# A change to a kernel

A Trainium2 kernel in raw Bass. Each change is traced through the code before it is run; then its result is given, and at the end why.

## The inputs

From the reference program:

~~~python
D_MODEL = 2048
BATCH = 1
SEQ = 256
DEPTH = 1
CHUNK = 64
N_META = 16
Q_BLOCK = 128
N_BRANCH = 2
BRANCH_WIDTH = D_MODEL // 2
HD_A = 128
H_A = BRANCH_WIDTH // HD_A
KV_A = H_A // 2
ROT_A = HD_A // 4
H_IDX = D_MODEL // 128
D_IDX = 64
ROT_IDX = D_IDX // 4
TOPK_MAX = 256
DK_B = 128
H_B = BRANCH_WIDTH // DK_B
DV_B = BRANCH_WIDTH // H_B
ROPE_THETA = 500000.0
EPS = 1e-6
SPLIT_SIZES = (H_A * HD_A, KV_A * HD_A, KV_A * HD_A, BRANCH_WIDTH,
               H_IDX * D_IDX, D_IDX, H_IDX,
               H_B * DK_B, H_B * DK_B, H_B * DV_B, BRANCH_WIDTH,
               N_BRANCH * D_MODEL)
N_IN = sum(SPLIT_SIZES)
GRID_W = 64
HEAD_DIM = 128
N_Q_HEADS = 8
N_KV_HEADS = 2
Q_PER_KV = N_Q_HEADS // N_KV_HEADS
ATTN_W = N_Q_HEADS * HEAD_DIM
KV_W = N_KV_HEADS * HEAD_DIM
ROPE_THETA_2 = 10000.0
HYENA_W = D_MODEL - ATTN_W
HYENA_GROUPS = 8
HYENA_ORDER = 2
SHORT_TAPS = 3
FILTER_EMB = 33
FILTER_HIDDEN = 64
DECAY_TARGET = 1e-2
FAST_DECAY_PCT = 0.3
def setup_inputs(seed=0):
    out = dict(first_inputs(seed))
    for name, value in second_inputs(seed + 1).items():
        if name != "x":
            out[name + "_2"] = value
    return out
def setup_inputs(seed=0):
    import zlib
    import numpy as np
    out = dict(_drawn_inputs(seed))
    spreads = {}
    factors = {'hgrn_lb_logits': 8.0,
     'norm_g': 3.246,
     'q_norm_g': 8.0,
     'k_norm_g': 8.0,
     'idx_k_norm_g': 5.973,
     'hgrn_out_norm_g': 17.35,
     'b_gate_2': 64.0,
     'hy_conv_b_2': 52.792,
     'flt_b1_2': 64.0,
     'flt_b2_2': 64.0,
     'flt_b3_2': 64.0,
     'flt_freq_2': 64.0,
     'q_norm_g_2': 37.091,
     'k_norm_g_2': 28.661,
     'mix_norm_g_2': 2.901,
     'flt_w1_2': 8.0,
     'flt_w2_2': 8.0,
     'flt_w3_2': 8.0,
     'flt_w4_2': 8.0,
     'ffn_norm_g_2': 8.0}
    for name, (base, spread) in spreads.items():
        noise = np.random.default_rng([zlib.crc32(name.encode()), seed]).standard_normal(out[name].shape)
        drawn = base * np.exp(spread * noise) if base else spread * noise
        out[name] = __import__('jax').numpy.asarray(drawn.astype(out[name].dtype))
    for name, factor in factors.items():
        out[name] = (out[name] * factor).astype(out[name].dtype)
    return out
~~~

## The kernel

This version passes the check below. Parts that the changes do not touch are left out, as marked.

~~~python
import math
from contextlib import ExitStack
import numpy as np
import concourse.bass as bass
from concourse import mybir
F32 = mybir.dt.float32
F32R = mybir.dt.float32r
I32 = mybir.dt.int32
ALU = mybir.AluOpType
ACT = mybir.ActivationFunctionType
AX_X = mybir.AxisListType.X
P = 128
D = 2048
T = 256
NT = T // P
# ... lines 16 to 18 left out
KT = D // P
W = 512
EPS = 1e-6
BW = D // 2
BKT = BW // P
HA, KVA, HD = 8, 4, 128
HI, DI = 16, 64
# ... lines 26 to 31 left out
LEVELS = 7
# ... lines 33 to 37 left out
FEATS, HID = 33, 64
# ... lines 39 to 46 left out
def hybrid_layers(nc, a, out):
    ctx = ExitStack()
    with ctx:
        base = 4224
        spot = [base]
        def at(name, shape, dt, offset):
            return nc.alloc_sbuf_tensor_at(name, shape, dt, offset=offset)
        def place(name, shape, dt=F32):
            t = at(name, shape, dt, spot[0])
            spot[0] += -(-4 * int(np.prod(shape[1:])) // 32) * 32
# ... lines 57 to 60 left out
        h_at = spot[0]
        h_hi = place("h_hi", [P, KT, TM], F32R)
        h_lo = place("h_lo", [P, KT, TM], F32R)
        x1_at = spot[0]
# ... lines 65 to 76 left out
        rope_am = place("rope_am", [META, 2, ROT_A // 2])
        rope_i = place("rope_i", [P, NT + 1, 2, ROT_I // 2])
        rope_2 = place("rope_2", [P, NT, 2, 2, 32])
        masks_at = spot[0]
        masks = place("masks", [P, LEVELS + 1, P], I32)
        ones = place("ones", [P, 1])
        ms = place("ms", [P, 16])
        rt = place("rt", [P, 16])
        rs = place("rs", [P, 16])
        nw = place("nw", [P, 16])
        rx = place("rx", [P, 4])
        sm = place("sm", [P, 3, 4])
        lb = place("lb", [P, 3, HB])
        feat_sum = place("feat_sum", [P, P])
        w1_hi = place("w1_hi", [P, FEATS + 1], F32R)
        w1_lo = place("w1_lo", [P, FEATS])
        inv_norm = place("inv_norm", [P, BKT])
        top8 = place("top8", [P, 8])
        stage_g = place("stage_g", [P, P])
        vec_g = place("vec_g", [P, 32])
        rsb = place("rsb", [P, TM])
        rope_q = place("rope_q", [P, NT, 4, ROT_A // 2])
        rope_k = place("rope_k", [P, NT, 4, ROT_A // 2])
        rope_km = place("rope_km", [META, 4, ROT_A // 2])
        rsq = place("rsq", [P, 2, NT, 4])
        gcol = place("gcol", [P, 1])
        LINE, PHASE = 256, 64
        d0 = spot[0] + (PHASE - spot[0]) % LINE
        KB = 1024
        y0 = d0 + 56 * KB
# ... lines 107 to 116 stand in the diff
        mg = at("mg", [P, KT, META], F32, y0 + 20 * KB)
        kwt = at("kwt", [DI + HI, TM], F32, y0 + 15 * KB)
        sqj = at("sqj", [P, P], F32, y0 + 31 * KB + 512)
        xt = at("xt", [P, NT, D], F32, d0)
        xm = at("xm", [META, D], F32, d0 + 16 * KB)
        junk = at("junk", [P, D], F32, d0 + 32 * KB)
        stage_a = at("stage_a", [96, P], F32, d0 + 40 * KB)
        stage_b = at("stage_b", [74, P], F32, d0 + 41 * KB)
        stage_c = at("stage_c", [37, P], F32, d0 + 42 * KB)
        z = at("z", [P, NT, D], F32, d0)
        sq = at("sq", [P, W], F32, x1_at + 13 * KB)
        v = at("v", [P, len(KEYS), KVA * HD], F32, d0 + 16 * KB)
        fbt = at("fbt", [P, HB, TM], F32, d0 + 21 * KB + 512)
        ib = at("ib", [P, NT, BW], F32, d0 + 30 * KB)
        ibm = at("ibm", [META, BW], F32, d0 + 38 * KB)
        FM_SLOTS = 3
        ibt = at("ibt", [P, FM_SLOTS, TM], F32, d0 + 42 * KB)
        kvt = at("kvt", [P, FM_SLOTS, TM], F32, d0 + 34 * KB)
        dg = at("dg", [P, TM], F32, d0 + 31 * KB)
        onesq = at("onesq", [P, P], F32, d0 + 33 * KB)
        qb = at("qb", [P, NT, BW], F32, d0 + 46 * KB)
        qa = at("qa", [P, NT, HA * HD], F32, d0 + 22 * KB)
        oa = at("oa", [P, NT, HA * HD], F32, d0 + 22 * KB)
# ... lines 140 to 145 left out
        a0 = y0
# ... lines 147 to 149 left out
        kit = at("kit", [P, TM], F32, a0 + 22 * KB)
        wi = at("wi", [P, NT, HI], F32, a0 + 24 * KB + 512)
        s0 = a0 + 24 * KB + 640
        score = at("score", [P, NT, TM], F32, s0)
        relu = at("relu", [P, 2, 2 * TM], F32, s0 + 2176)
        logit = at("logit", [P, 2, TM], F32, s0 + 2176)
        silu_a = at("silu_a", [P, BW], F32, a0 + 18 * KB)
        prob = at("prob", [P, 2, TM], F32, s0 + 2 * 2176)
        pt = at("pt", [P, 2, 3, P], F32, a0 + 14 * KB)
        g0 = a0
        forget = at("forget", [P, 4, TM], F32, g0)
        back = at("back", [P, 4, TM], F32, g0 + 4352)
        hkey = at("hkey", [P, 4, TM], F32, g0 + 2 * 4352)
        hq = at("hq", [P, 4, T], F32, g0 + 3 * 4352)
        ql = at("ql", [P, 4, T], F32, g0 + 3 * 4352 + 4096)
        kl = at("kl", [P, 4, T], F32, g0 + 3 * 4352 + 2 * 4096)
        attn = at("attn", [P, NT, 4, P], F32, g0 + 3 * 4352 + 3 * 4096)
        state = at("state", [P, 4, P], F32, g0 + 3 * 4352 + 4 * 4096)
        klm = at("klm", [P, 4, META], F32, g0 + 3 * 4352 + 4 * 4096 + 2048)
        kd = at("kd", [P, 4, P], F32, d0 + 16 * KB)
        kdm = at("kdm", [META, 4, P], F32, d0 + 18 * KB)
        merged = at("merged", [P, NT, D], F32, d0 + 22 * KB)
        sg = at("sg", [P, 2, NT, W], F32, d0 + 38 * KB)
# ... lines 173 to 179 stand in the diff
        f_m = at("f_m", [P, P], F32, d0 + 1024)
        f_r = at("f_r", [P, P], F32, d0 + 1536)
        f_h = at("f_h", [P, P], F32, d0 + 2048)
        f_w2 = at("f_w2", [P, P], F32, d0 + 2560)
        f_w3 = at("f_w3", [P, P], F32, d0 + 3072)
        f_w4 = at("f_w4", [P, 2 * BW], F32, d0 + 4 * KB)
        decay = at("decay", [P, NT, BW], F32, d0 + 12 * KB)
        taps = at("taps", [P, 2, NT, BW], F32, d0 + 20 * KB)
        absd = at("absd", [P, 2, NT, BW], F32, d0 + 36 * KB)
        t_cos = at("t_cos", [P, 2, P], F32, d0 + 76 * KB)
        t_sin = at("t_sin", [P, 2, P], F32, d0 + 78 * KB)
        i_cos = at("i_cos", [P, 2, P], F32, d0 + 56 * KB)
        i_sin = at("i_sin", [P, 2, P], F32, d0 + 58 * KB)
        even = at("even", [P, W], F32, d0 + 88 * KB)
        zx = at("zx", [P, 2, 2, W], F32, d0 + 40 * KB)
        ut = at("ut", [P, 3 * BKT, T], F32, h_at)
        qt2 = at("qt2", [P, HQ2, T], F32, h_at)
# ... lines 197 to 203 stand in the diff
        kt2 = at("kt2", [P, HKV2, T], F32, d0 + 44 * KB)
# ... lines 205 to 211 stand in the diff
        ya_lo = at("ya_lo", [P, BKT, T], F32R, f_at + 24 * KB)
        yh = at("yh", [P, 2, 2, BKT // 2, T], F32R, d0 + 60 * KB)
        merged2 = at("merged2", [P, KT, T], F32, h_at)
# ... lines 215 to 225 stand in the diff
        rest = at("rest", [P, 3, P], F32, x1_at + 6144)
        part = at("part", [P, 3, P], F32, x1_at + 7680)
        names = ["total", "shift", "lost", "lost2"]
        gp = {n: at(n, [P, P], F32, x1_at + 9216 + 512 * i) for i, n in enumerate(names)}
        ps = [ctx.enter_context(nc.psum_tensor(f"ps{i}", [P, W], F32)) for i in range(8)]
        def sem(name):
            return ctx.enter_context(nc.semaphore(name))
        consts_in = sem("consts_in")
        later_in = sem("later_in")
        stages_in = sem("stages_in")
        squared = sem("squared")
        rs_ready = sem("rs_ready")
        turn_lo = sem("turn_lo")
        turn_hi = sem("turn_hi")
        turn_done = sem("turn_done")
        kw_stage = sem("kw_stage")
        kw_in = sem("kw_in")
        first_in = sem("first_in")
        x_in = [sem(f"x_in{c}") for c in range(4)]
        meta_in = sem("meta_in")
        meta_stage = sem("meta_stage")
        raw_first = sem("raw_first")
        first_hi = sem("first_hi")
# ... lines 249 to 270 left out
        dve_step = sem("dve_step")
# ... lines 272 to 324 left out
        gate_biased = sem("gate_biased")
# ... lines 326 to 425 left out
        H_BANK = [2 + k % 6 for k in range(KT)]
# ... lines 427 to 450 left out
        assert HG_AT[0] >= ZB_AT + 4 and TOP_AT[1] + 8 < ATT_AT + 2 * HA and HG_END[1] + 10 <= 8 * Q_P1
# ... lines 452 to 462 left out
        QT2_AT = [17, 25]
        KT2_AT = 33
        ATT2_AT = 36
        ATT2_BANK = [2, 5, 6]
        U_AT = [8 * (3 + v // 2) + 4 * (v % 2) + 3 + FM_KEEP for v in range(12)]
        ROW2_AT = 8
        Z_AT = U_AT[7] + 3
        ZT_AT = Z_AT + 2
        ZT_BANK = [7, 6, 2, 5]
        ZS_AT = [67, 68, 75, 79]
        ZS_BANK = [(2, 5), (6, 7), (2, 5), (2, 5)]
        ZX_AT = [70, 71, 79, 82]
        ZP_AT = [[72, 73, 75, 76, 77, 78], [85, 86, 87, 89, 90, 91]]
        YH_AT = [79, 80, 93, 95]
        N_STREAM2 = 8 * (Q_OUT2 - Q_PROJ2)
        O1, S2, O2, FF = 8 * Q_OUT1, 8 * Q_PROJ2, 8 * Q_OUT2, 8 * Q_FFN
        TURNS = [
            [(O1 - 8, 0), (O1 - 7, 1), (O1 - 5, 0), (O1 - 4, 1), (O1 - 3, 3), (O1 - 2, 4), (O1 + 3, 3), (O1 + 3, 4)],
            [(O1 + 21, 2), (O1 + 24, 2), (O1 + 27, 2), (O1 + 29, 5), (O1 + 30, 2), (O1 + 31, 6), (S2 + 3, 6), (S2 + 3, 7)],
            [(O2 - 14, 0), (O2 - 13, 0), (O2 - 12, 0), (O2 - 11, 0), (O2 - 8, 0), (O2 - 6, 0), (O2 - 1, 0), (O2 + 1, 0)],
            [(O2 + 11, 6), (O2 + 12, 7), (O2 + 19, 6), (O2 + 20, 7), (O2 + 27, 6), (O2 + 28, 7), (FF + 1, 2), (FF + 1, 7)],
        ]
        STAT2_AT = [S2 + 6, FF + 6]
# ... lines 486 to 494 stand in the diff
                return x.rearrange("p i (k s n) -> p i k s n", s=2, n=n)[:, :, :, which, :]
            return x.rearrange("p (k s n) -> p k s n", s=2, n=n)[:, :, which, :]
        def unit_heads_before(u):
            return sum(len(heads) for _b, heads in IDX_UNITS[:u])
        def tile_rows(w, r0, rows, cols):
            return w[r0:r0 + rows, cols].rearrange("(k p) n -> p k n", p=P)
        @block.sync
        def _(sp):
            def load_x(c):
                cols = slice(c * W, (c + 1) * W)
                for b in range(NT):
                    sp.dma_start(xt[:, b, cols], a["x"][0][b * P:(b + 1) * P, cols]).then_inc(x_in[c], 16)
            def load_unit(q, s, src, width=W, first=False):
                if not first:
                    sp.wait_ge(split_lo, 8 * q + 2 * s - 6)
                dst = raw[:, s, :, 0:width]
                if len(src.shape) == 2:
                    dst = dst.rearrange("p k n -> p (k n)")
                sp.dma_start(dst, src).then_inc(raw_in[s], 16)
            def load_cols(q, w, cols, width=W, first=False):
                for s in range(4):
                    load_unit(q, s, tile_rows(w, s * W, W, cols), width, first)
            def load_branches(q, w0, w1, cols):
                for s in range(4):
                    load_unit(q, s, tile_rows((w0, w1)[s // 2], (s % 2) * W, W, cols))
            first_cols = slice(CHUNKS[0][0], CHUNKS[0][0] + W)
# ... lines 521 to 529 left out
            sp.dma_start(kw_raw[:, :, :], tile_rows(w_in, 0, D, slice(C_KI, C_KI + DI + HI))).then_inc(kw_in, 16)
            def load_halves(q, w, c0):
                for s in range(4):
                    sp.wait_ge(split_lo, 8 * q + 2 * s - 6)
                    sp.dma_start(raw[:, s, :, :].rearrange("p k (e n) -> p (k e) n", e=2),
                                 tile_rows(w, (s % 2) * BW, BW, slice(c0 + (s // 2) * T, c0 + (s // 2) * T + T))
                                 ).then_inc(raw_in[s], 16)
            for q, (c0, width, m) in enumerate(CHUNKS):
                if m:
                    load_halves(q, w_in, c0)
                elif q:
                    load_cols(q, w_in, slice(c0, c0 + width), width)
            for j in range(3):
                load_branches(Q_P1 + j, w_branch[0], w_branch[1], slice(j * W, (j + 1) * W))
            for i in range(2):
                load_cols(Q_P1 + 3 + i, w_in, slice(C_GATES + 3 * W + i * D, C_GATES + 4 * W + i * D))
            load_branches(Q_P1 + 5, w_branch[0], w_branch[1], slice(3 * W, 4 * W))
            sp.wait_ge(sg_used, 4)
            sp.dma_start(x1[:, :, :], a["x"][0].rearrange("(b p) d -> p b d", p=P)).then_inc(x1_in, 16)
            for j in range(4):
                load_cols(Q_OUT1 + j, w_out, slice(j * W, (j + 1) * W))
            def load_gates(c):
                load_halves(GATE_QUAD[c], a["w_in_2"][0], GATES2[c])
            def load_branches2(j):
                for s in range(4):
# ... lines 555 to 557 left out
                    sp.dma_start(raw[:, s, :, :].rearrange("p k (e n) -> p (k e) n", e=2),
                                 tile_rows(w, 0, BW, slice(c0, c0 + T))).then_inc(raw_in[s], 16)
            for n in range(N_U):
# ... lines 561 to 563 left out
                load_cols(Q_PROJ2 + n, a["w_in_2"][0], slice(CHUNKS2[n], CHUNKS2[n] + W))
# ... lines 565 to 572 left out
            for j in range(4):
                load_cols(Q_OUT2 + j, a["w_out_2"][0], slice(j * W, (j + 1) * W))
# ... lines 575 to 584 left out
            for s in range(4):
                q = Q_DOWN + FKT // 4 - 1
                sp.wait_ge(split_lo, 8 * q + 2 * s - 6)
                sp.dma_start(raw[:, s, :, :].rearrange("p (k e) n -> p k (e n)", e=2),
                             tile_rows(a["w_ffn_down_2"][0], D_FF - 4 * P + (s % 2) * 2 * P, 2 * P,
                                       slice((s // 2) * BW, (s // 2) * BW + BW))).then_inc(raw_in[s], 16)
# ... lines 591 to 597 left out
        def _(pool):
# ... lines 599 to 635 left out
            assert len(later_loads) == N_LATER
            assert len(const_loads) == N_CONSTS and len(stage_loads) == N_STAGES
# ... lines 638 to 685 left out
            for half in range(2):
                rows = slice(HID * half, HID * half + HID)
                pool.dma_start(f_w2[rows, rows], a["flt_w2_2"][0]).then_inc(fw_in, 16)
                pool.dma_start(f_w3[rows, rows], a["flt_w3_2"][0]).then_inc(fw_in, 16)
            for half in range(2):
                rows = slice(HID * half, HID * half + HID)
                pool.dma_start(f_w4[rows, :], a["flt_w4_2"][0]).then_inc(late_in, 16)
# ... lines 693 to 699 left out
        def _(act):
# ... lines 701 to 793 left out
            def keep_units(g):
                for n in FM_BACK:
                    c0 = CHUNKS[n][0]
                    for u in range(4):
                        if g == 8 * n + 3 + 4 * (u // 2) + FM_COPY + 2 * (u % 2):
                            act.wait_ge(fm_turned, fm_turn(n, u) + 1)
                            first = C_IB if c0 >= C_IB else c0
                            cols = slice(c0 - first + u * P, c0 - first + (u + 1) * P)
# ... lines 802 to 810 left out
            def keep_bank(dst, bank, rows=P, func=ACT.Copy, c0=0):
                return act.activation(dst, ps[bank][0:rows, c0:c0 + int(np.prod(dst.shape[1:]))], func)
# ... lines 813 to 836 left out
            def attention_step(g):
                for b in range(3):
                    if g == KA_AT + 1 + b:
                        act.wait_ge(rs_ready, n_roots[0])
                        for h in range(KVA):
                            cols = slice(h * HD, (h + 1) * HD)
# ... lines 843 to 927 left out
            def branch_step(g):
                if 2 <= g < KT // 2:
# ... lines 930 to 968 left out
            def keep_y_hi(g):
                for i, (at_slot, bank) in enumerate(YT):
                    if g == at_slot + 2:
                        act.wait_ge(y_turned, i + 1)
                        keep_bank(y_hi[:, i // 4, 2 * (i % 4):2 * (i % 4) + 2, :].rearrange("p k t -> p (k t)"),
# ... lines 974 to 1073 left out
            def hyena_step(g):
# ... lines 1075 to 1093 left out
                if 0 <= w < 4:
                    act.wait_ge(z_turned, 4)
                    for i in (2 * w, 2 * w + 1):
                        act.activation(ut[:, 2 * BKT + i, :], ut[:, 2 * BKT + i, :], ACT.Copy,
# ... lines 1098 to 1109 left out
            for n in range(Q_OUT2 - Q_PROJ2):
                for h in range(8):
# ... lines 1112 to 1118 left out
                    if h == 2 and Q_PROJ2 + n - 1 in GATE_QUAD:
# ... lines 1120 to 1122 left out
                        for f in range(4):
                            gate = sg2[:, (c // 2) % 2, c % 2, f // 2, (f % 2) * T:(f % 2 + 1) * T]
# ... lines 1125 to 1133 left out
            def sigmoid_gate(n):
                act.wait_ge(g_kept, n + 1)
                act.activation(hact[:, :, :], gact[:, :, :], ACT.Sigmoid).then_inc(g_sig, 1)
# ... lines 1137 to 1148 left out
            def round_hid(k, par, first):
                if not first:
                    act.wait_ge(half_done, 8 * (Q_DOWN + k - 1))
                act.activation(st_hi[:, par, :, :], hid[:, bass.ds(k * 4, 4), :], ACT.Copy).then_inc(hs_hi, 1)
# ... lines 1153 to 1173 left out
        def _(dve):
# ... lines 1175 to 1224 left out
            dve.tensor_copy(vec_a[:, 0:KT], ps[1][:, 0:KT]).then_inc(vec_kept, 1)
# ... lines 1226 to 1404 left out
            def hgrn_step(g, half):
# ... lines 1406 to 1430 left out
                if e >= 8 and r == 0 and lev <= LEVELS:
                    if half == 0 and lev == 0:
                        dve.wait_ge(later_in, 16 * N_LATER)
                    for c in range(NT):
                        dve.wait_ge(level_prod, 2 * (L0 + lev) + c + 1)
                        if lev:
                            n = 2 ** (lev - 1)
                            rows = P // 2 if lev == LEVELS else P
                            ins = dve.copy_predicated(
                                half_blocks(attn[0:rows, c, :, :], lev),
                                half_blocks(masks[0:rows, lev, :], lev).unsqueeze(1).broadcast_to(
                                    [rows, 4, P // 2 // n, n]),
                                ps[6 + c][0:rows, 0:2 * P].rearrange("p (h k n) -> p h k n", h=4, n=n))
# ... lines 1444 to 1488 left out
                if e == 9:
                    dve.wait_ge(squared, (3 + half + 1) * NT)
                    rstd(P, 8, HD)
                    for c in range(NT):
                        for i in range(4):
                            cols = slice((h0 + i) * HD, (h0 + i + 1) * HD)
# ... lines 1495 to 1498 left out
            def branch_step(g):
                if 2 <= g < KT // 2:
                    for k in (2 * g, 2 * g + 1):
                        keep_h_lo(k)
                if g == META_AT + 2:
                    dve.wait_ge(meta_stage, 1)
                    dve.tensor_tensor(mg[:, :, :], ps[2][:, 0:KT * META].rearrange("p (k t) -> p k t", t=META),
                                      vec_a[:, 0:KT].unsqueeze(2).broadcast_to([P, KT, META]),
# ... lines 1507 to 1515 left out
                if g == VEC_AT + 2:
                    for i, (bank, c0, dst, first, n) in enumerate(((6, 0, vec_a, KT, 96), (7, 0, vec_b, 0, 74),
# ... lines 1518 to 1586 left out
            def keep_y_lo(g):
                for i, (at_slot, bank) in enumerate(YT):
                    if g == at_slot + 2:
                        dve.wait_ge(y_hi_kept, i + 1)
                        part = slice(2 * (i % 4), 2 * (i % 4) + 2)
                        dve.tensor_tensor(y_lo[:, i // 4, part, :].rearrange("p k t -> p (k t)"), ps[bank][:, :],
                                          y_hi[:, i // 4, part, :].rearrange("p k t -> p (k t)").bitcast(F32),
# ... lines 1594 to 1634 left out
            def filter_step(g):
# ... lines 1636 to 1691 left out
                if g == SPEC_AT + 1:
                    dve.wait_ge(f_norm, 1)
                    dve.reciprocal(inv_norm[:, :], ps[2][:, 0:BKT]).then_inc(inv_kept, 1)
# ... lines 1695 to 1745 left out
            def attention2_step(g):
# ... lines 1747 to 1775 left out
                if r == 0 and 0 <= i < 8:
                    c = slice(2 * (i % 2), 2 * (i % 2) + 2)
# ... lines 1778 to 1782 left out
                if r == 0 and 0 <= i < 8:
                    c = slice(2 * (i % 2), 2 * (i % 2) + 2)
# ... lines 1785 to 1790 left out
            def hyena_step(g):
# ... lines 1792 to 1821 left out
                if g == Z_AT:
                    dve.wait_ge(u_conv, 16)
                    dve.tensor_tensor(ut[:, 2 * BKT:, :], ut[:, 2 * BKT:, :], ut[:, BKT:2 * BKT, :],
# ... lines 1825 to 1860 left out
                for r in range(4):
                    if g == YH_AT[r] + 4:
# ... lines 1863 to 1868 left out
                        for x in range(2):
                            i = 2 * r + x
                            cols = slice(x * T, (x + 1) * T)
                            dve.scalar_tensor_tensor(tmp[:, cols].rearrange("p (n s) -> p s n", s=2),
                                                     ps[6 + r % 2][:, cols].rearrange("p (s n) -> p s n", s=2),
                                                     inv_norm[:, i:i + 1],
                                                     ut[:, 2 * BKT + i, :].rearrange("p (n s) -> p s n", s=2),
# ... lines 1876 to 1884 left out
            def gate_half(q, half):
# ... lines 1886 to 1889 left out
                for x in range(2):
                    ins = dve.tensor_tensor(sg2[:, (c // 2) % 2, c % 2, half, x * T:(x + 1) * T],
                                            ps[3 * (1 - half) + x][:, 0:T], rsb[:, 0:T], ALU.mult)
                ins.then_inc(gate_biased, 1)
            def branch_half(q, i, half):
# ... lines 1895 to 1899 left out
                for x in range(2):
                    dst = mt2[:, 2 * half + x, :] if i else merged2[:, 4 * j + 2 * half + x, :]
                    ins = dve.tensor_tensor(dst, ps[((2, 5), (6, 7))[half][x]][:, 0:T],
                                            sg2[:, j % 2, i, half, x * T:(x + 1) * T], ALU.mult)
# ... lines 1904 to 1934 left out
            def scale_gate(n):
                dve.wait_ge(half_done, 8 * (Q_FFN + 2 * n) + 8)
                for x in range(4):
                    ins = dve.tensor_tensor(gact[:, x, :], ps[FF_BANKS[0][x]][:, 0:T], rsb[:, 0:T], ALU.mult)
                ins.then_inc(g_kept, 1)
            def gate_product(n):
                dve.wait_ge(g_sig, n + 1)
                dve.tensor_tensor(gact[:, :, :], gact[:, :, :], hact[:, :, :], ALU.mult).then_inc(g_prod, 1)
                dve.wait_ge(g_prod, 2 * n + 1)
                dve.tensor_tensor(gact[:, :, :], gact[:, :, :], rsb[:, 0:T].unsqueeze(1).broadcast_to([P, 4, T]),
                                  ALU.mult).then_inc(g_prod, 1)
            def up_product(n):
                dve.wait_ge(half_done, 8 * (Q_FFN + 1 + 2 * n) + 8)
                dve.wait_ge(g_prod, 2 * n + 2)
                for x in range(4):
                    ins = dve.tensor_tensor(hid[:, bass.ds(n * 4 + x, 1), :].rearrange("p k t -> p (k t)"),
                                            ps[FF_BANKS[1][x]][:, 0:T], gact[:, x, :], ALU.mult)
                ins.then_inc(hid_ready, 1)
                dve.wait_ge(hid_ready, n + 1)
            def ffn(n, first, second=False, last=False):
# ... lines 1955 to 1963 left out
                for h in range(8):
                    split_half(Q_FFN + 1 + 2 * n, h)
                    if first and h == 0:
                        dve.memset(onesq2[:, :], 1.0)
                        for b in range(NT):
                            ins = dve.tensor_scalar(dg2[:, b * P:(b + 1) * P], ident[:, :], rx[:, b:b + 1], None, ALU.mult)
# ... lines 1970 to 1980 left out
            def rest_hid(k, par):
                dve.wait_ge(hs_hi, k + 1)
                dve.tensor_tensor(st_lo[:, par, :, :], hid[:, bass.ds(k * 4, 4), :],
                                  st_hi[:, par, :, :].bitcast(F32), ALU.subtract).then_inc(hs_lo, 1)
# ... lines 1985 to 2014 left out
        def _(pe):
# ... lines 2016 to 2038 left out
                    for w, (at_slot, bank) in enumerate(TURNS[e]):
                        if g == at_slot and e != 2:
                            if e % 2 == 0:
                                pe.wait_ge(br_kept, 4 * (e // 2) + w // 2 + 1)
                            else:
                                pe.wait_ge(x1_ready, 4 * (e // 2) + w // 2 + 1)
                            if e == 0:
                                pe.wait_ge(gate_sig, 2 if w >= 4 else 1)
                            if e == 1:
                                pe.wait_ge(inv_kept, 1)
                                if w >= 3:
                                    pe.wait_ge(f_done, 4)
                            if e == 3:
                                pe.wait_ge(br_half, 16)
                            held = [v for v in range(w) if TURNS[e][v][1] == bank]
                            if held:
                                pe.wait_ge(turn_lo, 8 * e + held[-1] + 1)
                            for x in range(2):
                                for b in range(NT):
                                    c = (2 * w + x) * P
                                    ins = pe.transpose(ps[bank][:, x * T + b * P:x * T + (b + 1) * P],
                                                       src[:, b, c:c + P], ident[:, :])
                            ins.then_inc(turn_done, 1)
            def turned(e, h):
# ... lines 2063 to 2069 stand in the diff
                    if new is not None:
                        turned(new, h)
                    if fresh:
                        pe.wait_ge(y_lo_kept, max(h + 1, 2))
                    first_step = isinstance(q, int) and q == 0 and h == 0
                    if isinstance(q, int) and q == 0 and h:
                        pe.wait_ge(h_lo_kept, 2 * h + 2)
                    if first_step:
                        for e in range(2):
                            pe.wait_ge(h_lo_kept, e + 1)
                            pe.wait_ge((first_lo, split_lo)[e], 1)
                            for i, dst in enumerate(dsts):
                                ins = product(dst, left(e, i), w_hi[:, 0, e, 0:width], w_lo[:, 0, e, 0:width],
                                              e == 0, False)
                    else:
                        pe.wait_ge(split_hi, 8 * q + h + 1)
                        for e in range(2):
                            k = 2 * x + e
                            for i, dst in enumerate(dsts):
                                by_high(dst, left(k, i), w_hi[:, h % 4, e, 0:width], k == 0)
                        pe.wait_ge(split_lo, 8 * q + h + 1)
                        for e in range(2):
                            k = 2 * x + e
                            for i, dst in enumerate(dsts):
# ... lines 2094 to 2102 left out
            def chunk_fm(q, step):
                for h in range(8):
# ... lines 2105 to 2111 left out
                    by_tile(q, h, 4 * (h % 4), h_moving, [ps[3 * half + x][:, 0:TM] for x in range(2)], KT - 1)
# ... lines 2113 to 2115 left out
                for n in FM_BACK:
                    c0 = CHUNKS[n][0]
                    for u in range(4):
                        if g == 8 * n + 3 + 4 * (u // 2) + FM_TURN + 2 * (u % 2):
                            t = fm_turn(n, u)
                            pe.wait_ge(fm_kept, fm_unit(n, u) + 1)
                            pe.wait_ge(ki_kept, 1)
                            if t:
                                pe.wait_ge(fm_back, t)
                            if c0 == C_IB and u == 0:
                                pe.wait_ge(o_kept, NT * HA)
                            src = (ibt if c0 >= C_IB else kvt)[:, t % FM_SLOTS, :]
                            if c0 == C_VA:
                                for b, (k, n_k) in enumerate(KEYS):
                                    ins = pe.transpose(ps[2][0:n_k, b * P:(b + 1) * P], src[:, k:k + n_k], ident[:, :])
                                ins.then_inc(fm_turned, 1)
                                continue
                            pe.transpose(ps[2][0:META, 0:P], src[:, 0:META], ident[:, :])
                            for b in range(NT):
                                ins = pe.transpose(ps[2][:, (b + 1) * P:(b + 2) * P],
                                                   src[:, META + b * P:META + (b + 1) * P], ident[:, :])
                            ins.then_inc(fm_turned, 1)
            def h_tile(k, i):
                cols = slice(0, META) if i == 2 else slice(META + i * P, META + (i + 1) * P)
# ... lines 2140 to 2146 stand in the diff
            def turn_h(k):
                if k % 4 == 0:
                    pe.wait_ge(x_in[k // 4], 16 * NT)
                if k >= 6:
                    pe.wait_ge(h_lo_kept, k - 6 + 1)
                bank = ps[H_BANK[k]]
                for b in range(NT):
                    ins = pe.transpose(bank[:, b * P:(b + 1) * P], xt[:, b, k * P:(k + 1) * P], ident[:, :])
                ins.then_inc(h_turned, 1)
            pe.wait_ge(warm_ready, 1)
            warm(2)
            pe.wait_ge(first_in, 16 * N_FIRST)
            pe.transpose(ps[1][:, 0:KT], stage_a[0:KT, :], ident[0:KT, 0:KT]).then_inc(vec_turned, 1)
            warm(1, T)
            for k in range(4):
                turn_h(k)
            warm(1)
            warm(1, T)
            def attention_step(g):
                if g == KIT_AT:
                    pe.wait_ge(ki_ready, 1)
                    pe.transpose(ps[2][:, 0:META], ki2[0:META, NT, :, :].rearrange("p c d -> p (c d)"),
                                 ident[0:META, 0:META])
                    for b in range(NT):
# ... lines 2171 to 2184 left out
                if 0 <= u < len(IDX_UNITS) and u % 2 == 0:
# ... lines 2186 to 2192 left out
                    for x in range(len(heads)):
                        for e in range(2):
                            h = IDX_UNITS[u + e][1][x]
                            rows = slice(e * DI, e * DI + DI)
                            ins = pe.matmul(ps[6 + e][:, x * nk:(x + 1) * nk], qit[rows, h // 2, b * P:(b + 1) * P],
                                            kit[rows, 0:nk], start=True, stop=True)
# ... lines 2199 to 2227 left out
                if r == 0 and 0 <= i < NT * HA:
                    b, h = i // HA, i % HA
                    cols = slice((h // 2) * HD, (h // 2) * HD + HD)
# ... lines 2231 to 2254 left out
            def hgrn_step(g, half):
# ... lines 2256 to 2273 left out
                if e == 6 or (e >= 7 and (e - 7) % pitch == 0 and lev <= LEVELS):
# ... lines 2275 to 2278 left out
                    for c in range(NT):
                        if lev:
                            pe.wait_ge(level_kept, 2 * (L0 + lev - 1) + c + 1)
                        for i in range(4):
                            cols = slice(c * P, (c + 1) * P)
                            if lev:
                                rows = P // 2 if lev == LEVELS else P
                                ins = pe.matmul(ps[6 + c][0:rows, i * (P // 2):(i + 1) * (P // 2)].rearrange(
                                    "p (k n) -> p k n", n=2 ** (lev - 1)), kl[:, i, c * P:c * P + rows],
# ... lines 2288 to 2294 left out
                vals = [slice((h0 + i) * HD, (h0 + i + 1) * HD) for i in range(4)]
# ... lines 2296 to 2342 left out
            def branch_step(g):
                y_step(g)
                if g < KT // 2 - 2:
                    for k in (2 * g + 4, 2 * g + 5):
                        turn_h(k)
                if g == META_AT:
                    pe.wait_ge(meta_in, 16)
                    pe.wait_ge(h_lo_kept, KT - 3)
                    for k in range(KT):
# ... lines 2352 to 2354 left out
                if g == KW_AT:
                    pe.wait_ge(kw_stage, 2)
                    pe.wait_ge(meta_stage, 4)
                    for k in range(KT):
                        ins = product(ps[2][0:DI + HI, 0:TM], (kw_hi[:, k, :], kw_lo[:, k, :]), h_hi[:, k, :],
                                      h_lo[:, k, :], k == 0, k == KT - 1)
                    ins.then_inc(kw_stage, 1)
                if g == KWT_AT:
# ... lines 2363 to 2365 left out
                    for i in range(3):
                        cols = slice(0, META) if i == 2 else slice(META + i * P, META + (i + 1) * P)
# ... lines 2368 to 2392 left out
            def filter_step(g):
# ... lines 2394 to 2398 left out
                for c in range(2):
                    if g == TAPS_AT[c]:
# ... lines 2401 to 2405 left out
                        for part in range(2):
                            i = 2 * part + c
                            for half in range(2):
                                rows = slice(HID * half, HID * half + HID)
                                pe.matmul(ps[OUT_BANK[2 * half + part]][:, :], f_h[rows, :],
                                          f_w4[rows, i * W:(i + 1) * W], start=True, stop=True).then_inc(f_out, 1)
                if g == SPEC_AT - 1:
# ... lines 2413 to 2415 left out
                    for i in range(BKT):
# ... lines 2417 to 2420 left out
                if r == 0 and 0 <= i < 4:
# ... lines 2422 to 2425 left out
                    cols = slice(c * W, (c + 1) * W)
# ... lines 2427 to 2430 left out
            def branches(q, n, first=False, step=None):
                for i in range(2):
# ... lines 2433 to 2435 left out
                    def y_tile(k, b):
                        cols = slice(b * P, (b + 1) * P)
                        return y_hi[:, i, k, cols], y_lo[:, i, k, cols]
# ... lines 2439 to 2508 left out
            def hyena_step(g):
# ... lines 2510 to 2513 left out
                if 0 <= w < 4:
# ... lines 2515 to 2518 left out
                    for x in range(4):
                        i = 4 * (w % 2) + x
                        src = ut[:, 2 * BKT + i, :].rearrange("p (n s) -> p s n", s=2)[:, b, :]
# ... lines 2522 to 2528 left out
                            pe.wait_ge(z_formed, i if i == 3 else 1)
                        for b in range(NT):
                            ins = pe.matmul(ps[ZS_BANK[i][b]][:, :], (t_cos, t_sin)[part][:, b, :],
                                            zt[:, b, c * W:(c + 1) * W], start=True, stop=True)
                        ins.then_inc(z_spec, 1)
                for r in range(4):
                    if g == YH_AT[r]:
                        pe.wait_ge(y_spec, r // 2 + 1)
                        if r == 1:
                            pe.wait_ge(u_conv, 24)
                        if r >= 2:
                            pe.wait_ge(y_done, r - 1)
                        for x in range(2):
                            i = (2 * r + x) % 4
                            for b in range(NT):
                                for part in range(2):
                                    ins = pe.matmul(ps[6 + r % 2][:, x * T + b * P:x * T + (b + 1) * P],
                                                    spec[:, 2 * part + b, i * P:(i + 1) * P],
                                                    (i_cos, i_sin)[part][:, b, :], start=(part == 0), stop=(part == 1))
                        ins.then_inc(yh_prod, 1)
            def chunk_wide(q, h, k0, moving, banks, last, step=None):
                by_tile(q, h, k0, moving, [ps[bank][:, 0:T] for bank in banks], last)
                if step is not None:
# ... lines 2552 to 2558 stand in the diff
                return ya_hi[:, k, :], ya_lo[:, k, :]
            def gate2(q):
                c = GATE_QUAD.index(q)
                for h in range(8):
                    half = h // 4
                    if h % 4 == 0:
                        if c:
                            pe.wait_ge(gate_biased, 2 * c - 1 + half)
                        else:
                            pe.wait_ge(u_turned, 11 + half)
                    chunk_wide(q, h, 4 * (h % 4), x1_moving, (3 * (1 - half), 3 * (1 - half) + 1), KT - 1, branch2_step)
            def branches2(q):
                j = P_QUAD.index(q)
                pe.wait_ge(yh_lo_kept, 4)
                for h in range(8):
                    i, half = h // 4, h // 2 % 2
                    if h % 2 == 0 and 4 * j + h // 2 >= 2:
                        pe.wait_ge(br_half, 4 * j + h // 2 - 1)
                    chunk_wide(q, h, 4 * (h % 2), (yh_moving, ya_moving)[i], ((2, 5), (6, 7))[half], BKT - 1)
            def chunk_u(n, step):
                q, m = Q_PROJ2 + n, n - 3
                for h in range(8):
                    half = h // 4
                    if h % 4 == 0:
                        if m:
                            pe.wait_ge(u_turned, 2 * m - 1 + half)
                        else:
                            pe.wait_ge(chunk_kept, N_PROJ + 2 + half)
                    by_tile(q, h, 4 * (h % 4), x1_moving, [ps[3 * (1 - half) + x][:, 0:T] for x in range(2)], KT - 1)
                    step(8 * q + h)
                    turn_step(8 * q + h)
            def branch2_step(g):
                attention2_step(g - 8 * Q_PROJ2)
                hyena_step(g - 8 * Q_PROJ2)
            for n in range(Q_OUT2 - Q_PROJ2):
                q = Q_PROJ2 + n
                if 3 <= n < N_U:
                    chunk_u(n, branch2_step)
                elif q in GATE_QUAD:
                    gate2(q)
                elif q in P_QUAD:
                    branches2(q)
                else:
                    if n == 2:
                        pe.wait_ge(chunk_kept, N_PROJ + n - 1)
                    else:
                        pe.wait_ge(x1_ready, 3 + n)
                    chunk(q, range(8), x1_tile, [ps[3 * (n % 2) + b][:, :] for b in range(NT)], step=branch2_step,
# ... lines 2607 to 2613 stand in the diff
                        turned(new, 2 * (2 * (h // 4) + h % 2) + 1)
                    by_tile(q, h, 8 * (h // 4) + 4 * (h % 2), ht_moving,
                            [ps[banks[2 * (h // 2 % 2) + x]][:, 0:T] for x in range(2)], KT - 1)
                    if step is not None:
                        step(h)
            def turn_ff(h):
                turn_step(FF + h)
            def ffn(n, first):
                q = Q_FFN + 2 * n
                if first:
                    pe.wait_ge(x1_ready, 7)
                    chunk_ff(q, FF_BANKS[0], new=3, step=turn_ff)
                else:
                    pe.wait_ge(g_kept, n)
                    chunk_ff(q, FF_BANKS[0])
                if not first:
                    pe.wait_ge(hid_ready, n)
                def row_scale(h):
                    if h == 0:
                        pe.wait_ge(dg_ready, 3)
                        pe.matmul(ps[7][:, 0:T], onesq2[:, :], dg2[:, :], start=True, stop=True).then_inc(rsb_prod, 1)
                    if h == 1:
                        pe.wait_ge(rsb_kept, 3)
                chunk_ff(q + 1, FF_BANKS[1], step=row_scale if first else None)
# ... lines 2638 to 2640 left out
            def down_step(k, par, h, s, outs, first, last):
                pe.wait_ge(split_hi, 8 * (Q_DOWN + k) + h + 1)
                for bank, e, cols in outs:
                    by_high(ps[bank][:, :], (st_hi[:, par, s, cols], st_lo[:, par, s, cols]), w_hi[:, h % 4, e, :], first)
                pe.wait_ge(split_lo, 8 * (Q_DOWN + k) + h + 1)
                for bank, e, cols in outs:
                    ins = pe.matmul(ps[bank][:, :], st_hi[:, par, s, cols], w_lo[:, h % 4, e, :], start=False, stop=last)
                ins.then_inc(half_done, 1)
            def down_last(k, par):
                pe.wait_ge(hs_lo, k + 1)
                for h in range(8):
                    s = 2 * (h // 2 % 2) + h % 2
                    outs = [(4 * b + 2 * (h // 4) + e, e, slice(b * P, (b + 1) * P)) for e in range(2) for b in range(NT)]
                    if h == 7:
                        pe.wait_ge(split_lo, 8 * (Q_DOWN + k) + h + 1)
                        for bank, e, cols in outs:
                            product(ps[bank][:, :], (st_hi[:, par, s, cols], st_lo[:, par, s, cols]),
# ... lines 2658 to 2660 left out
            def down(k, par, first):
                pe.wait_ge(hs_lo, k + 1)
                for h in range(8):
                    s = h // 2
                    down_step(k, par, h, s, [(4 * b + 2 * (h % 2) + e, e, slice(b * P, (b + 1) * P))
# ... lines 2666 to 2696 left out
    at = np.arange(T, dtype=f)
# ... lines 2698 to 2737 left out
~~~

## The check

Each version is built for the chip and then run in the instruction-level simulator with its race detector on. The run must end, and the outputs must be finite and agree with the reference within bounds. A version can fail by a data race, a semaphore race, a deadlock, NaN or inf, wrong values, a read of memory that it has not written, or a refusal by the build. The simulator fills memory that was never written with NaN and refuses most reads of bytes that still belong to an earlier tile. The race detector takes semaphore waits and drains, with what follows from them, as order. Queue order serves between TensorE's matmuls and transposes, except in the row-tile case below; on another engine it does not order a compute instruction's write after an earlier compute instruction's read, whatever the distance. It also counts as data races, when nothing orders them, two engines on one PSUM bank and 32-partition quadrant, reads included; two matmuls from different row tiles of one tiling mode into one bank and quadrant; and two Pool instructions in which different Q7 cores both read or both write the same 16 partitions, the cores being counted from each operand's start partition. A wait on an engine's compute instruction covers its earlier compute instructions. Most reads of SBUF or PSUM bytes last written under another tensor's name are refused, padding included.

## Change 1, to the kernel above

~~~diff
--- before.py
+++ after.py
@@ -107,10 +107,11 @@
         assert y0 + 34 * KB <= nc.sbuf_usable_end, (y0 + 34 * KB, nc.sbuf_usable_end)
         f_at = h_at + (PHASE - h_at) % LINE
         hf_hi = at("hf_hi", [P, KT, T], F32R, f_at)
-        hf_lo = at("hf_lo", [P, KT, T], F32R, f_at + 17 * KB)
-        assert f_at + 33 * KB <= x1_at
-        y_hi = at("y_hi", [P, 2, BKT, T], F32R, y0)
-        y_lo = at("y_lo", [P, 2, BKT, T], F32R, y0 + 16 * KB)
+        hf_lo01 = at("hf_lo01", [P, 2, T], F32R, f_at + 16 * KB + 192)
+        hf_lo = at("hf_lo", [P, KT - 2, T], F32R, f_at + 18 * KB + LINE)
+        assert f_at + 32 * KB + LINE <= x1_at
+        y_hi = at("y_hi", [P, 2, BKT, T], F32R, y0 + 64)
+        y_lo = at("y_lo", [P, 2, BKT, T], F32R, y0 + 16 * KB + 64)
         kw_raw = at("kw_raw", [P, KT, DI + HI], F32, y0)
         kw_hi = at("kw_hi", [P, KT, DI + HI], F32R, y0 + 5 * KB)
         kw_lo = at("kw_lo", [P, KT, DI + HI], F32R, y0 + 10 * KB)
@@ -173,7 +174,9 @@
         sg_early = at("sg_early", [P, 2, 2, NT, W], F32, x1_at)
         mt = at("mt", [P, NT, W], F32, d0 + 46 * KB)
         junk2 = at("junk2", [P, D], F32, h_at)
-        x1t = at("x1t", [P, 4, 2, 4, T], F32R, d0)
+        x1t_hi0 = at("x1t_hi0", [P, 4, T], F32R, d0)
+        x1t_lo0 = at("x1t_lo0", [P, 4, T], F32R, d0 + 4 * KB + 128)
+        x1t = at("x1t", [P, 3, 2, 4, T], F32R, d0 + 8 * KB + LINE)
         filt = at("filt", [P, 2, 4, W], F32, d0 + 60 * KB)
         f_arg = at("f_arg", [P, P], F32, d0)
         f_n = at("f_n", [P, P], F32, d0 + 512)
@@ -197,7 +200,7 @@
         uq = at("uq", [P, 2, NT, W], F32, h_at + 8 * KB)
         zt = at("zt", [P, NT, BW], F32, h_at + 8 * KB)
         sq2 = at("sq2", [P, W], F32, h_at + 16 * KB)
-        u = at("u", [P, 2, 2, T], F32, d0 + 32 * KB)
+        u = at("u", [P, 2, 2, T], F32, d0 + 32 * KB + LINE)
         dgm = at("dgm", [P, T], F32, d0 + 46 * KB)
         onesm = at("onesm", [P, P], F32, d0 + 47 * KB)
         ukv = at("ukv", [P, NT, W], F32, d0 + 40 * KB)
@@ -205,7 +208,7 @@
         p2 = at("p2", [P, 2, 2, T], F32, d0 + 46 * KB)
         pt2 = at("pt2", [P, 2, 2, NT, P], F32, d0 + 50 * KB)
         spec = at("spec", [P, 4, W], F32, d0 + 48 * KB)
-        sg2 = at("sg2", [P, 2, 2, NT, W], F32, d0 + 32 * KB)
+        sg2 = at("sg2", [P, 2, 2, NT, W], F32, d0 + 32 * KB + LINE)
         ft = at("ft", [P, 2, W], F32, masks_at)
         rope_q2 = at("rope_q2", [P, NT, 2, 4, 32], F32, masks_at)
         ya_hi = at("ya_hi", [P, BKT, T], F32R, d0 + 80 * KB)
@@ -215,11 +218,11 @@
         mt2 = at("mt2", [P, 4, T], F32, h_at + 16 * KB)
         hid = at("hid", [P, FKT, T], F32, d0)
         hid_junk = at("hid_junk", [P, D], F32, d0)
-        st_hi = at("st_hi", [P, 2, 4, T], F32R, d0 + 44 * KB)
-        st_lo = at("st_lo", [P, 2, 4, T], F32R, d0 + 52 * KB)
-        gact = at("gact", [P, 4, T], F32, d0 + 60 * KB)
-        hact = at("hact", [P, 4, T], F32, d0 + 64 * KB)
-        dg2 = at("dg2", [P, T], F32, d0 + 68 * KB)
+        st_hi = at("st_hi", [P, 2, 4, T], F32R, d0 + 44 * KB + 64)
+        st_lo = at("st_lo", [P, 2, 4, T], F32R, d0 + 52 * KB + 64)
+        gact = at("gact", [P, 4, T], F32, d0 + 60 * KB + LINE)
+        hact = at("hact", [P, 4, T], F32, d0 + 64 * KB + LINE)
+        dg2 = at("dg2", [P, T], F32, d0 + 68 * KB + LINE)
         onesq2 = at("onesq2", [P, P], F32, d0 + 70 * KB)
         zf = at("zf", [P, 3, 3, P], F32, x1_at)
         prod = at("prod", [P, 3, P], F32, x1_at + 4608)
@@ -486,9 +489,18 @@
         def turned_operand(e):
             def part(w):
                 if e in (1, 2):
-                    return [x1t[:, w // 2, i, 2 * (w % 2):2 * (w % 2) + 2, :] for i in range(2)]
-                return [x[:, 2 * w:2 * w + 2, :] for x in (hf_hi, hf_lo)]
+                    rows = slice(2 * (w % 2), 2 * (w % 2) + 2)
+                    if w < 2:
+                        return [x1t_hi0[:, rows, :], x1t_lo0[:, rows, :]]
+                    return [x1t[:, w // 2 - 1, i, rows, :] for i in range(2)]
+                return [hf_hi[:, 2 * w:2 * w + 2, :], hf_lo[:, 2 * w - 2:2 * w, :] if w else hf_lo01[:, :, :]]
             return part
+        def x1t_row(k, cols):
+            if k < 4:
+                return x1t_hi0[:, k, cols], x1t_lo0[:, k, cols]
+            return x1t[:, k // 4 - 1, 0, k % 4, cols], x1t[:, k // 4 - 1, 1, k % 4, cols]
+        def hf_row(k, cols):
+            return hf_hi[:, k, cols], hf_lo[:, k - 2, cols] if k >= 2 else hf_lo01[:, k, cols]
         def half_blocks(x, lev, which=1):
             n = 2 ** (lev - 1)
             if len(x.shape) == 3:
@@ -2063,7 +2075,7 @@
                 pe.wait_ge(turn_lo, 8 * e + h + 1)
             def x1_tile(k, i):
                 cols = slice(i * P, (i + 1) * P)
-                return x1t[:, k // 4, 0, k % 4, cols], x1t[:, k // 4, 1, k % 4, cols]
+                return x1t_row(k, cols)
             def chunk(q, halves, left, dsts, width=W, step=None, new=None, fresh=False):
                 n = 2 * len(halves)
                 for x, h in enumerate(halves):
@@ -2140,7 +2152,7 @@
                 return h_hi[:, k, cols], h_lo[:, k, cols]
             def merged_tile(k, i):
                 cols = slice(i * P, (i + 1) * P)
-                return hf_hi[:, k, cols], hf_lo[:, k, cols]
+                return hf_row(k, cols)
             def warm(n, cols=W):
                 for _ in range(n):
                     pe.matmul(ps[0][:, 0:cols], junk[:, 0:P], junk[:, 0:cols], start=True, stop=True)
@@ -2552,7 +2564,7 @@
                     step(8 * q + h)
                 turn_step(8 * q + h)
             def x1_moving(k):
-                return x1t[:, k // 4, 0, k % 4, :], x1t[:, k // 4, 1, k % 4, :]
+                return x1t_row(k, slice(0, T))
             def yh_moving(k):
                 return yh[:, k // 4, 0, k % 4, :], yh[:, k // 4, 1, k % 4, :]
             def ya_moving(k):
@@ -2607,7 +2619,7 @@
                           new=1 if n == 0 else None)
             output(Q_OUT2, 4, x1_tile, 2)
             def ht_moving(k):
-                return hf_hi[:, k, :], hf_lo[:, k, :]
+                return hf_row(k, slice(0, T))
             def chunk_ff(q, banks, new=None, step=None):
                 for h in range(8):
                     if new is not None:
~~~

### Trace

1. The hunks, in order.
- Hunk 1: `hf_lo` splits into `hf_lo01` (2 rows) and `hf_lo` (14 rows) at new offsets, and the assert changes. `y_hi` and `y_lo` move up 64 bytes.
- Hunk 2: `x1t` splits into `x1t_hi0`, `x1t_lo0` and a three-group `x1t`.
- Hunk 3: `u` moves up 256 bytes.
- Hunk 4: `sg2` moves up 256 bytes.
- Hunk 5: `st_hi` and `st_lo` move up 64; `gact`, `hact` and `dg2` move up 256.
- Hunk 6: new indexing in `turned_operand`; new helpers `x1t_row` and `hf_row`.
- Hunks 7 to 10: `x1_tile`, `merged_tile`, `x1_moving` and `ht_moving` call the helpers.
- No semaphore, wait, PSUM bank or instruction is added or removed.

2. Does the new assert hold? The definition of `TM` is left out, but `slice(META + i * P, META + (i + 1) * P)` for two tiles after 16 meta columns gives 272. `h_hi` and `h_lo` take 16·272·4 = 17408 bytes each, so `x1_at` = `h_at` + 34816. `f_at` is at most `h_at` + 255, and `f_at` + 32768 + 256 is at most `h_at` + 33279. The assert holds.

3. Layout of the `hf` tensors, relative to `f_at`: `hf_hi` 0 to 16384, `hf_lo01` 16576 to 18624, `hf_lo` 18688 to 18688 + 14·1024 = 33024. They are disjoint. The old `hf_lo` covered 17408 to 33792. The bytes 16576 to 17408 are new to it, so who else holds them? `h_hi`, `h_lo`, `ut`, `mt2` and `sq2` (both at `h_at` + 16 KB) lie there. With `f_at` − `h_at` under 256, `mt2` (4 KB), `ut` (24 KB) and `sq2` (2 KB, to `h_at` + 18432) all overlapped the old `hf_lo` too. What moves is the row that lands on them: rows 0 and 1, written at turn w = 0, now start lower. For e = 3 TensorE waits `pe.wait_ge(br_half, 16)` before every turn, which follows the `branch_half` writes of `mt2`. For e = 0 the waits on `br_kept` and `gate_sig` precede the turn. The old rows 0 and 1 were also written at w = 0 over `h_lo` bytes. The lines that keep the turned halves are left out.

4. Indexing of `hf`. The writer `part(w)` parses as `[hf_hi rows, (hf_lo rows if w else hf_lo01)]`. For w = 0 it gives `hf_lo01[:, :, :]`, shape [P, 2, T]. For w = 1 it gives `hf_lo` rows 0:2, logical k = 2, 3. For w = 4 rows 6:8, logical 8, 9. For w = 7 rows 12:14, inside `KT - 2` = 14. The reader `hf_row(k)` gives `hf_lo01[:, k]` for k = 0, 1, and `hf_lo[:, k - 2]` otherwise: k = 2 reads row 0, k = 15 reads row 13. The conditional is lazy, so no negative index is formed. Each row is read under the name that wrote it.

5. Layout and indexing of `x1t`, relative to `d0`: `x1t_hi0` 0 to 4096, `x1t_lo0` 4224 to 8320, `x1t` 8448 to 8448 + 24576 = 33024. The writer for w = 0, 1 uses rows 0:2 and 2:4 of the two small tensors; w = 2 uses group 0, w = 7 group 2 rows 2:4. The reader for k = 3 takes `x1t_hi0[:, 3]`, k = 4 group 0 row 0, k = 15 group 2 row 3. These agree with k = 2w, 2w + 1. All starts are multiples of 32 bytes and the dtype stays `F32R`, as the matmul operands had before.

6. `x1t` now ends 256 bytes past 32 KB. `u` and `sg2` start at 32768 + 256 = 33024, exactly at its end. `taps` (20 to 36 KB) overlapped the last group already, and that group is still written at w = 6, 7, after `pe.wait_ge(f_done, 4)` for `w >= 3`. The shift also moves when bytes are first covered: `x1t_lo0` rows 2:4 (w = 1) now reach 8320, inside `f_w4` (4096 to 12288), which w = 0 low rows already hit from 4096. Group 0 low rows 0:2 (w = 2) cover 12544 to 14592 in `decay`, as 12288 to 14336 did. The boundary to `taps` at 20480: group 1 high rows span 16640 to 20736, rows 2:4 written at w = 5, past the `w >= 3` wait. No turn below 3 reaches `taps`.

7. `u` is 2·2·256·4 = 4096 bytes: 33024 to 37120. It enters `absd` (from 36864) by 256 bytes. `absd` belongs to the filter stage, whose norm ends in `inv_kept`, and TensorE waits `pe.wait_ge(inv_kept, 1)` for e = 1 before any product from which `u` is kept. `ukv` and `zx` start at 40960, clear of it.

8. `sg2` is 2·2·2·512·4 = 16384 bytes. It ended at 49152 and now ends at 49408. `spec` starts at 48 KB = 49152, so the last 256 bytes of `sg2` lie on `spec[:, 0, 0:64]`. Is the write ordered after the last read of `spec`? Those bytes are the last 64 elements of `sg2[:, 1, 1, 1, T:2T]`, so `(c // 2) % 2` = 1, `c % 2` = 1, half = 1: first at c = 3. The writer is VectorE in `gate_half`. TensorE reads `spec[:, 0, i*P:...]` with i = 0 at r = 0 and r = 2, slots `YH_AT` 79 and 93. The gate quads follow the `chunk_u` quads; `U_AT` has 12 units over quads 3 to 8, so gates begin at quad 9, slot 72, at the earliest. Gates c = 0, 1 fill `sg2[:, 0]`. The definition of `GATE_QUAD` is left out. With four gate quads in a row, c = 3 is quad 12, slots 96 to 103, after slot 93. Its half 1 products end near slot 103. `gate_half` reads `ps` of that quad, and its wait lines are left out. The Trainium skill (PSUM — Partial Sum Buffer) states that matmuls start and complete in program order, so a wait on those products covers the reads at 93 and 95. The VectorE writes of `spec` come before: TensorE waits `pe.wait_ge(y_spec, r // 2 + 1)`, value 2 at r = 2. No printed line reads `spec` after slot 95. `p2` and `pt2` lie at 47104 to 51200 and above; `p2` overlapped `sg2` before in the same `[:, 1, 1]` part.

9. `y_hi` covers `y0` + 64 to 16448, `y_lo` 16448 to 32832, under the asserted 34 KB. `y0` + 32 KB is `d0` + 88 KB, where `even` sits, so `y_lo` enters it by 64 bytes. Who writes `even`, and when, is left out; it stands among the second-layer tensors, and its neighbours `t_cos`, `t_sin` and `ya_hi` already lie inside `y`. `sqj` (`y0` + 32256 to 32768) was already under `y_lo`. The `y_hi` tail enters `pt` (14 to 17 KB) bytes that `y_lo` held before. `silu_a` at `y0` + 18432 meets `y_lo` rows two and later as before: row 1 now ends at 18496, 64 bytes into it. Rows 0, 1 are kept at i = 0 after `y_turned` 1; the lines that finish with `silu_a` are left out, so this stays open.

10. Feed-forward tensors. `hid` is D_FF/128 rows of 1 KB from `d0`, unchanged. `st_hi` 45120 to 53312, `st_lo` 53312 to 61504, `gact` 61696 to 65792, `hact` 65792 to 69888, `dg2` 69888 to 70912, `onesq2` from 71680. All are disjoint, and their earlier tenants `filt` and `yh` (60 to 76 KB) covered these bytes before.

11. Weighing. Indexing, bounds and the assert close on printed lines, and no fault is certain. The riskiest new access is the c = 3 write of `sg2` over `spec`, closed by the TensorE order after `pe.wait_ge(y_spec, r // 2 + 1)` and the last reads at `YH_AT`. Possible faults, in order: `y_lo` over `silu_a` or `even`, then `sg2` over `spec` if c = 3 comes earlier. A pass is the likelier result.

Verdict before the run: it passes the check (chance of passing: 66 in 100).

### Result

The version failed with a data race.

~~~text
RaceCondition: Single-core race (core 0)
READ(zx_173) without proper synchronization with prior op WRITE(sg2_187) which is DVE instruction #1237, but this READ is only synchronized with DVE instructions through #1234.
Prior Instruction I-6513 : DVE TensorTensor out=[dt.float32@sg2_187_set+1792:[[4096, 128], [1, 256]]] in=[dt.float32@ps1_set:[[512, 128], [1, 256]], dt.float32@rsb_85_set:[[272, 128], [1, 256]]] op=AluOpType.mult  update:S[gate_biased]++1
Current Instruction I-6514 : DVE TensorTensor out=[dt.float32@spec_186_set+512:[[2048, 128], [1, 512]]] in=[dt.float32@spec_186_set:[[2048, 128], [1, 512]], dt.float32@zx_173_set:[[2048, 128], [1, 512]]] op=AluOpType.subtract  update:S[dve_step]++1
~~~

## Trying a fix

VectorE read `zx` while its own preceding write to `sg2` was unsynchronised (through #1234, write #1237). The `sg2` write is at element 1792 = 1024 + 512 + 256: `sg2[:, 0, 1, 1, T:2 * T]`, written by `gate_half`. With the base at 32 KB + `LINE` it covers `d0` + 40192 to 41216, while `zx` starts at 40960 and is still live. Hunk 4 set this off: step 7 compared only `u` with `zx`, step 8 only `spec`. Undoing hunk 4 alone would put the first tile on the tail of `x1t`, which ends at 33024; only 7936 bytes separate that from `zx`. So `sg2` needs its old base, with its first 1 KB tile elsewhere. `f_at` + 32 KB + `LINE` is clear of `hf_lo` and `ya_lo`. The old base also takes `sg2` off `spec`.

~~~diff
--- before.py
+++ after.py
@@ -209,5 +209,7 @@
         pt2 = at("pt2", [P, 2, 2, NT, P], F32, d0 + 50 * KB)
         spec = at("spec", [P, 4, W], F32, d0 + 48 * KB)
-        sg2 = at("sg2", [P, 2, 2, NT, W], F32, d0 + 32 * KB + LINE)
+        sg2 = at("sg2", [P, 2, 2, NT, W], F32, d0 + 32 * KB)
+        sg2_first = at("sg2_first", [P, T], F32, f_at + 32 * KB + LINE)
+        assert f_at + 33 * KB + LINE <= x1_at
         ft = at("ft", [P, 2, W], F32, masks_at)
         rope_q2 = at("rope_q2", [P, NT, 2, 4, 32], F32, masks_at)
@@ -500,4 +502,8 @@
                 return x1t_hi0[:, k, cols], x1t_lo0[:, k, cols]
             return x1t[:, k // 4 - 1, 0, k % 4, cols], x1t[:, k // 4 - 1, 1, k % 4, cols]
+        def sg2_tile(pair, i, half, x):
+            if pair == 0 and i == 0 and half == 0 and x == 0:
+                return sg2_first[:, :]
+            return sg2[:, pair, i, half, x * T:(x + 1) * T]
         def hf_row(k, cols):
             return hf_hi[:, k, cols], hf_lo[:, k - 2, cols] if k >= 2 else hf_lo01[:, k, cols]
@@ -1134,5 +1140,5 @@
                         act.wait_ge(vec_kept, 5)
                         for f in range(4):
-                            gate = sg2[:, (c // 2) % 2, c % 2, f // 2, (f % 2) * T:(f % 2 + 1) * T]
+                            gate = sg2_tile((c // 2) % 2, c % 2, f // 2, f % 2)
                             col = (GATES2[c] - PROJ2_W) // P + f
                             ins = act.activation(gate, gate, ACT.Sigmoid, bias=vec_g[:, col:col + 1])
@@ -1901,5 +1907,5 @@
                     dve.wait_ge(br_half, 2 * (c - 3))
                 for x in range(2):
-                    ins = dve.tensor_tensor(sg2[:, (c // 2) % 2, c % 2, half, x * T:(x + 1) * T],
+                    ins = dve.tensor_tensor(sg2_tile((c // 2) % 2, c % 2, half, x),
                                             ps[3 * (1 - half) + x][:, 0:T], rsb[:, 0:T], ALU.mult)
                 ins.then_inc(gate_biased, 1)
@@ -1913,5 +1919,5 @@
                     dst = mt2[:, 2 * half + x, :] if i else merged2[:, 4 * j + 2 * half + x, :]
                     ins = dve.tensor_tensor(dst, ps[((2, 5), (6, 7))[half][x]][:, 0:T],
-                                            sg2[:, j % 2, i, half, x * T:(x + 1) * T], ALU.mult)
+                                            sg2_tile(j % 2, i, half, x), ALU.mult)
                 ins.then_inc(br_half, 1)
                 if i:
~~~

Every `sg2` tile but the first returns to its old bytes, so the first four half tiles end at `zx`. The first tile no longer touches the tail of `x1t`; its new 1 KB ends at most 34303 bytes past `h_at`, below `x1_at` at 34816, over old `h_lo` bytes likely long consumed. Risks are a left-out use of `sg2` or of that space, and a later fault in the moved feed-forward tensors. Each seems small, so a pass is likelier. Chance of passing: 79 in 100.

The patched version passed the check.

The pass confirms that the old base, with the first tile in `sg2_first`, removes the race; the patched version was not run on a chip. It cures the fault, since no `sg2` byte lies on live `zx`, and gives up hunk 4's shift of `sg2`. "step 8 only `spec`" is false: step 8 also named `p2` and `pt2`. That no left-out tensor uses the new place was a guess, untested alone.

## Why change 1 failed

The rule comes from the message: a VectorE read needs a wait that covers the earlier write of the same bytes, on the same engine too, where an explicit drain also serves. The Trainium skill (VectorE: DVE Perf Modes) agrees that consecutive VectorE instructions can read stale data. Before the change only the layout protected these lines, the first slot ending exactly where `zx` starts.

A chip would be harmed (not run): `branch_half` reads `sg2` later, so both tensors are live, and a wait alone would leave gate values in `zx`.

The trace in hindsight. Step 8 went wrong. It tested only the end of `sg2`, against `spec`, `p2` and `pt2`, and passed over the first slot with "Gates c = 0, 1 fill `sg2[:, 0]`". The index `(c // 2) % 2` shows two 8192-byte slots written at different times, and step 7 had already quoted 40960 for `zx`. `ZX_AT` 79, 82 and `ZP_AT` 85 to 91 likely mark `zx` as live just when step 8's own schedule puts c = 1 (slots 80 to 87). Step 6 made this inner-boundary test for `x1t`; step 8 did not.

The last sentence of step 10 is false for `st_hi` and most of `st_lo`: they start at 45120 and 53312, while `filt` and `yh` cover only 61440 and up. The check accepted both tensors.

Step 8's "four gate quads in a row" was a guess, so its order for `sg2` over `spec` was not closed. Step 11 was wrong to rank that write as the riskiest new access, and its list of possible faults left out `sg2[:, 0]` over `zx`. The patched version removes the overlap with `spec`, so whether it is a fault was not tested. It keeps `y_lo` over `silu_a` and `even`, which the check accepted.

To carry over. When a multi-slot buffer placed by hand over other tensors is shifted, recompute the byte range of every slot, not only the two ends. Compare each slot's range with the tensors beneath it that are still live when that slot is written.
